# A change to a kernel

A Trainium2 kernel in Tile. Each change is traced through the code before it is run; then its result is given, and at the end why.

## The inputs

From the reference program:

~~~python
D_MODEL = 1024
BATCH = 1
SEQ = 512
DEPTH = 1
DEC_BATCH = 8
DEC_SEQ = 16
PAST_LEN = 1024
CHUNK = 64
N_MEM = 256
EPS = 1e-6
A_HEADS = 8
A_HEAD_DIM = 64
A_WIDTH = A_HEADS * A_HEAD_DIM
A_PAST_CHUNKS = 8
A_WINDOW = A_PAST_CHUNKS * CHUNK
A_BAND = A_WINDOW + CHUNK
A_MAX_REL = 128
A_N_REL = 2 * A_MAX_REL + 1
B_HEADS = 4
B_HEAD_DIM = 128
B_WIDTH = B_HEADS * B_HEAD_DIM
B_CONV = 4
C_HEADS = 16
C_HEAD_DIM = 64
C_INNER = C_HEADS * C_HEAD_DIM
C_GROUPS = 2
C_STATE = 128
C_XBC = C_INNER + 2 * C_GROUPS * C_STATE
C_CONV = 4
X_HEADS = 4
X_HEAD_DIM = D_MODEL // X_HEADS
D_FF = 2816
F_CONV = 3
IN_SPLITS = (3 * A_WIDTH, 3 * B_WIDTH, B_HEADS, B_HEADS, B_WIDTH, C_INNER, C_XBC, C_HEADS, 3 * D_MODEL)
N_IN = 3 * A_WIDTH + 3 * B_WIDTH + 2 * B_HEADS + B_WIDTH + C_INNER + C_XBC + C_HEADS + 3 * D_MODEL
kernel_name = 'hybrid_chunk_stream_encoder_step'
~~~

The reference program's inputs, by name, type and shape:

~~~text
x_prompt: float32 [1, 512, 1024]
x_sample: float32 [8, 16, 1024]
cache_attn_k: float32 [1, 8, 512, 8, 64]
cache_attn_v: float32 [1, 8, 512, 8, 64]
state_b_conv: float32 [1, 8, 3, 1536]
state_b_rec: float32 [1, 8, 4, 128, 128]
state_c_conv: float32 [1, 8, 3, 1536]
state_c_ssm: float32 [1, 8, 16, 64, 128]
state_ffn_conv: float32 [1, 8, 2, 2816]
cache_mem_k: float32 [1, 8, 256, 4, 256]
cache_mem_v: float32 [1, 8, 256, 4, 256]
mem_prompt: float32 [1, 256, 1024]
norm_mix: float32 [1, 1024]
w_in: float32 [1, 1024, 9240]
a_rel_bias: float32 [1, 257, 8]
b_conv_w: float32 [1, 4, 1536]
b_a_log: float32 [1, 4]
b_dt_bias: float32 [1, 4]
b_norm: float32 [1, 128]
c_conv_w: float32 [1, 4, 1536]
c_conv_b: float32 [1, 1536]
c_dt_bias: float32 [1, 16]
c_a_log: float32 [1, 16]
c_d: float32 [1, 16]
c_norm: float32 [1, 1024]
w_br_a: float32 [1, 512, 1024]
w_br_b: float32 [1, 512, 1024]
w_br_c: float32 [1, 1024, 1024]
w_out: float32 [1, 1024, 1024]
norm_x: float32 [1, 1024]
norm_mem: float32 [1, 1024]
wx_q: float32 [1, 1024, 1024]
wx_k: float32 [1, 1024, 1024]
wx_v: float32 [1, 1024, 1024]
wx_o: float32 [1, 1024, 1024]
norm_ffn: float32 [1, 1024]
w_up: float32 [1, 1024, 5632]
f_conv_w: float32 [1, 3, 2816]
f_conv_b: float32 [1, 2816]
w_down: float32 [1, 2816, 1024]
norm_final: float32 [1024]
~~~

## The kernel

This version passes the check below. Parts that the changes do not touch are left out, as marked.

~~~python
from contextlib import ExitStack
import concourse.bass as bass
import concourse.tile as tile
from concourse import mybir
from concourse.masks import make_identity
F32 = mybir.dt.float32
F32R = mybir.dt.float32r
I32 = mybir.dt.int32
AF = mybir.ActivationFunctionType
ALU = mybir.AluOpType
AX = mybir.AxisListType
PSUM = bass.MemoryType.PSUM
DRAM = bass.MemoryType.DRAM
P = 128
D = 1024
NK = 8
NT = 5
TOK = 640
HALF = 320
FF = 2816
NFF = 22
EPS = 1e-6
NEG = -3.0e38
FA, FS, FB, FC, FP, FX = 0.4, 0.8, 0.9, 1.5, 1.4, 0.75
NGA = 4
LS, LC, LX = 2, 2, 3
SKA = 2
MAGIC = float(0x5F3759DF)
NU = 38
NQ = 18
NW = 6
NS = 32
class Enc:
    def __init__(self, ctx, tc, I, O):
        self.tc, self.nc, self.I, self.O = tc, tc.nc, I, O
        e = ctx.enter_context
        self.cst = e(tc.tile_pool(name="cst", bufs=1))
        self.xp4 = e(tc.tile_pool(name="xp4", bufs=4))
        self.up = e(tc.tile_pool(name="up", bufs=NU))
        self.wp = e(tc.tile_pool(name="wp", bufs=NW))
        self.qp = e(tc.tile_pool(name="qp", bufs=NQ))
        self.xpp = e(tc.tile_pool(name="xpp", bufs=2))
        self.sm = e(tc.tile_pool(name="sm", bufs=NS))
        self.ps = e(tc.tile_pool(name="ps", bufs=2, space=PSUM))
        self.dr = e(tc.tile_pool(name="dr", bufs=1, space=DRAM))
        self.n = 0
        self.units, self.posts, self.done, self.credit = [], [], set(), 0.0
    def nm(self, s):
        self.n += 1
        return f"{s}{self.n}"
    def U(self, s, dt=F32, shape=(P, TOK)):
        return self.up.tile(list(shape), dt, name=self.nm(s), tag="U")
    def Q(self, s):
        return self.qp.tile([P, P], F32, name=self.nm(s), tag="Q")
    def SM(self, s, shape, dt=F32):
        return self.sm.tile(list(shape), dt, name=self.nm(s), tag="sm")
    def C(self, s, shape, dt=F32):
        return self.cst.tile(list(shape), dt, name=s, tag=s)
    def PD(self, s):
        return self.ps.tile([P, 2, 512], F32, name=self.nm(s), tag="D", bufs=2)
    def PP(self, s):
        return self.ps.tile([P, 512], F32, name=self.nm(s), tag="P", bufs=4)
    def add(self, name, gen, after=()):
        self.units.append((name, gen, set(after)))
    def tick(self):
        self.posts = [g for g in self.posts if next(g, self) is not self]
    def step(self):
        if not self.units or not self.units[0][2] <= self.done:
            return None
        name, gen, _ = self.units[0]
        for us in gen:
            return us
        while self.posts:
            self.tick()
        self.done.add(name)
        self.units.pop(0)
        return 0.0
    def pump(self, us):
        self.credit += us
        while self.credit > 0:
            c = self.step()
            if c is None:
                self.credit = 0.0
                break
            self.credit -= c
    def need(self, *names):
        for name in names:
            while name not in self.done:
                assert self.step() is not None, name
    def drive(self, gen, k=1.0):
        for us in gen:
            self.pump(us * k)
    def weave(self, *gens, lead=0):
        gens = list(gens)
        for _ in range(lead):
# ... lines 96 to 106 left out
    def fmj(self, wk, X, post, m=P, c=0, nm="fm", split=False):
        ps = self.PD(nm)
        wk = wk() if callable(wk) else wk
        n = len(wk)
        X = X() if callable(X) else X
# ... lines 112 to 122 left out
        if g is not None and next(g, self) is not self:
            self.posts.append(g)
    def tmj(self, wk, X, cb, tiles=range(NT), nm="tm", t0=0):
        wk = wk()
        n = len(wk)
        tiles = list(tiles)
        for i in range(0, len(tiles), 2):
            ps = self.PD(nm)
            pair = tiles[i:i + 2]
            for j, t in enumerate(pair):
                for k in range(n):
                    wh, wl = wk[k]
                    xh, xl = X[k]
                    s = slice((t - t0) * P, (t - t0 + 1) * P)
                    for p, (a, b) in enumerate(((xh, wh), (xl, wh), (xh, wl))):
                        self.mm(ps[:, j, :256], a[:, s], b,
                                start=(k == 0 and p == 0), stop=(k == n - 1 and p == 2))
                    if k % 2:
                        yield 0.64
            self.tick()
            cb(pair, ps)
    def load2(self, out, in_):
        self.nc.sync.dma_start(out, in_)
    def mm(self, out, lhsT, rhs, start=True, stop=True):
        self.nc.tensor.matmul(out, lhsT=lhsT, rhs=rhs, start=start, stop=stop)
    def tr(self, out, in_):
        b = in_.base_partition() if callable(in_.base_partition) else in_.base_partition
        k = in_.shape[0]
        self.nc.tensor.transpose(out, in_, self.ident[b:b + k, b:b + k])
    def tt(self, out, a, b, op, eng=None):
        (eng or self.nc.vector).tensor_tensor(out, a, b, op=op)
    def stt(self, out, a, s, b, op0, op1):
        self.nc.vector.scalar_tensor_tensor(out, a, s, b, op0=op0, op1=op1)
    def act(self, out, in_, f=AF.Copy, **kw):
        self.nc.scalar.activation(out, in_, f, **kw)
    def load(self, out, in_):
        self.nc.sync.dma_start(out, in_)
    def store(self, out, in_):
        self.nc.sync.dma_start(out, in_)
    def split(self, h, l, x, eng=None):
        self.act(h, x)
        self.tt(l, x, h.bitcast(F32), ALU.subtract, eng)
    def rsqrt(self, v_in, scale, eps, post=1.0):
        nc, n = self.nc, v_in.shape[1]
# ... lines 167 to 173 left out
        for _ in range(3):
# ... lines 175 to 180 left out
            return r
        return y
    def sumsq(self, x, acc):
        n = x.shape[1]
        junk = self.Q("junk") if n <= P else self.U("junk", shape=(P, n))
        self.act(junk[:, :n], x, AF.Square, accum_out=acc)
    def weights(self, w, c0, width, k0, nk):
        per = 1024 // P // (width // P) if width >= P else 8
        out = []
        for a in range(0, nk, per):
            n = min(per, nk - a)
            raw = self.wp.tile([P, per, width], F32, name=self.nm("raw"), tag="raw", bufs=2,
                               padded_shape=None)
            src = w[(k0 + a) * P:(k0 + a + n) * P, c0:c0 + width]
            self.load(raw[:, :n, :], src.rearrange("(k p) c -> p k c", p=P))
            out += self.split_w(raw, n, width)
        return out
    def split_w(self, raw, n, width):
        out = []
        half = max(1, raw.shape[1] // 2)
        for b in range(0, n, half):
            m = min(half, n - b)
            h = self.wp.tile([P, half, width], F32R, name=self.nm("wh"), tag="wh")
            l = self.wp.tile([P, half, width], F32R, name=self.nm("wl"), tag="wl")
            x = raw[:, b:b + m, :]
            self.act(h[:, :m, :], x)
            self.last_l = self.nc.gpsimd.tensor_tensor(l[:, :m, :], x, h[:, :m, :].bitcast(F32), op=ALU.subtract)
            out += [(h[:, i, :], l[:, i, :]) for i in range(m)]
        return out
    def setup(self):
        nc, I = self.nc, self.I
        def ones(name):
            t = self.C(name, [P, P])
            nc.gpsimd.memset(t, 1.0)
            return t
        def keep(t, pattern, base, cm, op=ALU.is_ge):
            v = t
            if len(pattern) == 2:
                v = t.rearrange("p (a b) -> p a b", b=pattern[1][1])
            nc.gpsimd.affine_select(out=v, in_=v, pattern=pattern, compare_op=op, fill=0.0,
                                    base=base, channel_multiplier=cm)
        self.one = ones("one")
        self.mi = ones("mi")
        keep(self.mi, [[1, P]], 0, -1)
        self.ms = ones("ms")
        keep(self.ms, [[-1, P]], -1, 1)
        def block(t, b):
            keep(t, [[-b, P // b], [0, b]], 0, 1)
            keep(t, [[b, P // b], [0, b]], b - 1, -1)
        self.blk = ones("blk")
        block(self.blk, 16)
        self.mi_s = self.C("mi_s", [P, P])
        self.ms_s = self.C("ms_s", [P, P])
        self.tt(self.mi_s, self.mi, self.blk, ALU.mult, nc.gpsimd)
        self.tt(self.ms_s, self.ms, self.blk, ALU.mult, nc.gpsimd)
        self.msr, self.ms_sr = self.C("msr", [P, P], F32R), self.C("ms_sr", [P, P], F32R)
        self.act(self.msr, self.ms)
        self.act(self.ms_sr, self.ms_s)
        self.lvl = []
        prev = self.ident
        for s in (1, 2, 4, 8, 16, 32, 64):
            cur = self.one
            if s < 64:
                cur = self.Q("cb")
                nc.gpsimd.memset(cur, 1.0)
                block(cur, 2 * s)
            m = self.C(f"lvl{s}", [P, P])
            self.tt(m, cur, prev, ALU.subtract, nc.gpsimd)
            self.tt(m, m, self.mi, ALU.mult, nc.gpsimd)
            self.lvl.append(m)
            prev = cur
        nc.gpsimd.tensor_scalar(self.lvl[0], self.lvl[0], -1.0, 1.0, op0=ALU.mult, op1=ALU.mult)
        self.blkc = self.C("blkc", [P, 8])
        nc.gpsimd.memset(self.blkc, 1.0)
        keep(self.blkc, [[-16, 8]], 0, 1)
        keep(self.blkc, [[16, 8]], 15, -1)
        self.par = self.C("par", [P, 2])
        v = self.blkc.rearrange("p (a c) -> p c a", c=2)
        nc.vector.tensor_reduce(self.par, v, axis=AX.X, op=ALU.add)
        va = self.Q("va")
        r = 0
        self.vcol = {}
        for name, ap in (("bcw", I["b_conv_w"][0].rearrange("i (f p) -> (i f) p", p=P)),
                         ("ccw", I["c_conv_w"][0].rearrange("i (f p) -> (i f) p", p=P)),
                         ("ccb", I["c_conv_b"].rearrange("o (f p) -> (o f) p", p=P)),
                         ("cn", I["c_norm"].rearrange("o (f p) -> (o f) p", p=P)),
                         ("bn", I["b_norm"])):
            n = ap.shape[0]
            self.load(va[r:r + n, :], ap)
            self.vcol[name] = (0, r)
            r += n
        vb = self.Q("vb")
        q = 0
        for name, ap in (("fcw", I["f_conv_w"][0].rearrange("i (f p) -> (i f) p", p=P)),
                         ("fcb", I["f_conv_b"].rearrange("o (f p) -> (o f) p", p=P))):
            n = ap.shape[0]
            self.load(vb[q:q + n, :], ap)
            self.vcol[name] = (1, q)
            q += n
        self.vec = []
        for j, (t, n) in enumerate(((va, r), (vb, q))):
            ps = self.PP("vps")
            self.tr(ps[:, :n], t[:n, :])
# ... lines 284 to 294 left out
    def vc(self, name, i):
        j, r = self.vcol[name]
        return self.vec[j][:, r + i:r + i + 1]
    def conv_states(self):
        I = self.I
        self.cstate = {}
        for key, name, nf, h in (("b", "state_b_conv", 12, 3), ("c", "state_c_conv", 12, 3),
                                 ("f", "state_ffn_conv", NFF, 2)):
            rows = 8 * h
            dst = self.C(f"st_{key}", [P, nf, rows])
            src = I[name][0].rearrange("b i c -> (b i) c")
            for f0 in range(0, nf, 4):
                n = min(4, nf - f0)
                t = self.U("cs", shape=(P, 512))
                self.load(t[:rows, :n * P], src[:, f0 * P:(f0 + n) * P])
                ps = self.PP("csp")
                for j in range(n):
                    self.tr(ps[:, j * rows:(j + 1) * rows], t[:rows, j * P:(j + 1) * P])
                self.act(dst[:, f0:f0 + n, :], ps[:, :n * rows].rearrange("p (a b) -> p a b", b=rows))
            self.cstate[key] = dst
    def rel_table(self):
        nc = self.nc
        self.relt = self.dr.tile([P, 8, 384], F32, name="relt")
        for i in range(8):
            t = self.U("rel", shape=(P, 384))
            self.load(t[:, 127:384], self.I["a_rel_rev"][i].partition_broadcast(P))
            nc.gpsimd.tensor_copy(t[:, 0:127], t[:, 127:128].broadcast_to([P, 127]))
            self.store(self.relt[:, i, :], t)
    def rel_ap(self, h, nq, c0, n):
        return bass.AP(tensor=self.relt.tensor, offset=self.relt.offset + h * 384 + 127 + c0,
                       ap=[[8 * 384 - 1, nq], [1, n]])
    def grow(self, g):
        out = []
        for j in range(2):
            t = self.U("grow", shape=(P, 512))
            self.load(t, g[j * 512:(j + 1) * 512].partition_broadcast(P))
            out.append(t)
        return out
    def XT(self, nm):
        t = [[self.xp4.tile([P, 4, TOK], F32R, name=self.nm(nm + a), tag="X", bufs=4) for _ in range(2)] for a in "hl"]
        return t, [(t[0][k // 4][:, k % 4, :], t[1][k // 4][:, k % 4, :]) for k in range(NK)]
    def token_norm(self, x, nm):
        nc = self.nc
# ... lines 338 to 350 left out
        for _ in range(3):
# ... lines 352 to 354 left out
    def norm_tile(self, x, g, nm):
        r = self.token_norm(x, nm)
        for j in range(2):
            xn = self.U("xn", shape=(P, 512))
            self.stt(xn, x[j][:, :512], r[:, 0:1], g[j], ALU.mult, ALU.mult)
            ps = self.PP("nps")
            for i in range(4):
                self.tr(ps[:, i * P:(i + 1) * P], xn[:, i * P:(i + 1) * P])
            yield j, ps.rearrange("p (a b) -> p a b", b=P)
    def norm_T(self, x, gain, nm, tiles=range(NT), to=None):
        g = gain
        (H, L), X = to or self.XT(nm)
        for t in tiles:
            s = slice(t * P, (t + 1) * P)
            for j, ps in self.norm_tile(x[t], g, nm):
                self.act(H[j][:, :, s], ps)
                self.tt(L[j][:, :, s], ps, H[j][:, :, s].bitcast(F32), ALU.subtract)
        return X
    def load_x(self, t):
        src = self.I["x_prompt"][0, t * P:(t + 1) * P] if t < 4 else \
            self.I["x_sample"].rearrange("b s d -> (b s) d")
        out = []
        for j in range(2):
            x = self.U("x", shape=(P, 512))
            self.load(x, src[:, j * 512:(j + 1) * 512])
            out.append(x)
        return out
    def conv(self, ps, key, f, hist, taps, bias, lt):
        nc = self.nc
        step = hist + 16
        base = hist + 512
        xp = self.xpp.tile([P, 688], F32, name=self.nm("xp"), tag="xp")
        nc.gpsimd.memset(xp[:, :hist], 0.0)
        smp = xp[:, base:base + 8 * step].rearrange("p (b c) -> p b c", c=step)
        nc.vector.tensor_copy(smp[:, :, :hist], self.cstate[key][:, f, :].rearrange("p (b c) -> p b c", c=hist))
        self.act(xp[:, hist:hist + HALF], ps[:, 0, :HALF])
        self.act(xp[:, hist + HALF:base], ps[:, 1, :192])
        self.act(smp[:, :, hist:], ps[:, 1, 192:HALF].rearrange("p (b c) -> p b c", c=16))
        t, i, nb = lt
        nc.gpsimd.tensor_copy(t[:, i * hist:(i + 1) * hist], xp[:, 512:512 + hist])
        nc.gpsimd.tensor_copy(
            t[:, (nb + 8 * i) * hist:(nb + 8 * i + 8) * hist].rearrange("p (b c) -> p b c", c=hist),
            xp[:, 512 + step:512 + 9 * step].rearrange("p (b c) -> p b c", c=step)[:, :, :hist])
        n = base + 8 * step - hist
        acc = self.xpp.tile([P, 688], F32, name=self.nm("xc"), tag="xc")
# ... lines 400 to 406 left out
    def silu_conv(self, ps, key, f, hist, taps, bias, lt, nm):
        ap, as_ = self.conv(ps, key, f, hist, taps, bias, lt)
        o = self.U(nm)
        os = o[:, 512:].rearrange("p (b c) -> p b c", c=16)
        self.act(o[:, :512], ap, AF.Tanh)
        self.act(os, as_, AF.Tanh)
        self.stt(o[:, :512], o[:, :512], 1.0, ap, ALU.add, ALU.mult)
        self.stt(os, os, 1.0, as_, ALU.add, ALU.mult)
        return o
    def store_conv(self, lt, cols, hist, op, os):
        t, _, nb = lt
        pt = self.PP("cst")
        self.tr(pt[:9 * hist * nb, :P], t[:, :9 * hist * nb])
        o = self.Q("cso")
        self.act(o[:9 * hist * nb, :], pt[:9 * hist * nb, :P])
        s = os[0].rearrange("b i c -> (b i) c")
        for i, c in enumerate(cols):
            self.store(op[0, 0, :, c:c + P], o[i * hist:(i + 1) * hist, :])
            self.store(s[:, c:c + P], o[(nb + 8 * i) * hist:(nb + 8 * i + 8) * hist, :])
    def decays(self, X):
        nc = self.nc
        w = self.I["w_in"][0]
        raw = self.wp.tile([P, 8, 24], F32, name="rawd", tag="raw", bufs=2)
        wv = w.rearrange("(k p) c -> p k c", p=P)
        self.load(raw[:, :, 0:8], wv[:, :, 3072:3080])
        self.load(raw[:, :, 8:24], wv[:, :, 6152:6168])
        h = self.wp.tile([P, 8, 24], F32R, name="rawdh", tag="wh")
        l = self.wp.tile([P, 8, 24], F32R, name="rawdl", tag="wl")
        self.split(h, l, raw, nc.vector)
        yield from self.fmj([(h[:, k, :], l[:, k, :]) for k in range(NK)], X, self.decays_post, m=24, nm="dps")
    def decays_post(self, ps):
# ... lines 438 to 495 left out
        self.dt = self.sp[:, :, 4:20]
    def tr5(self, src, cols=None):
        p1, p2 = self.PP("t5a"), self.PP("t5b")
        for t in range(4):
            self.tr(p1[:, t * P:(t + 1) * P], src(t))
        self.tr(p2[:, :P], src(4))
        return p1, p2
    def gdn_dense(self, h, X):
        nc = self.nc
        w = self.I["w_in"][0]
        bc3 = lambda ap, n: ap.unsqueeze(2).broadcast_to([P, n, P])
        r5 = lambda t: t.rearrange("p (a b) -> p a b", b=P)
        res = self.RB[h] = {}
        lt = self.Q("lt")
        def post(kind):
            f = kind * 4 + h
            def run(ps):
                c = self.silu_conv(ps, "b", f, 3, [self.vc("bcw", i * 12 + f) for i in range(4)], None,
                                   (lt, kind, 3), "bc")
                if kind < 2:
                    res["qk"[kind]] = c
                    if kind == 1:
                        res["kqs"] = self.U("kqs", shape=(P, 8, 2, 16))
                        res["ss"] = self.SM("bss", [P, 2 * NT])
                    nc.gpsimd.tensor_copy(res["kqs"][:, :, 1 - kind, :],
                                          c[:, 512:].rearrange("p (a b) -> p a b", b=16))
                yield
                ss = res["ss"]
                p1, p2 = self.tr5(lambda t: c[:, t * P:(t + 1) * P])
                if kind == 1:
                    o = res["kd"] = self.U("btm")
                    self.act(o[:, :512], p1)
                    self.act(o[:, 512:], p2[:, :P])
                if kind < 2:
                    for t in range(NT):
                        self.sumsq(p1[:, t * P:(t + 1) * P] if t < 4 else p2[:, :P],
                                   ss[:, kind * NT + t:kind * NT + t + 1])
                if kind == 0:
                    r = self.rsqrt(ss, 1.0, EPS)
                    sc = res["sc"] = self.SM("bsc", [P, 5, NT])
                    rq, rk = r[:, :NT], r[:, NT:]
                    self.stt(sc[:, 0, :], ss[:, NT:], EPS, rk, ALU.add, ALU.mult)
                    self.tt(sc[:, 1, :], rk, rk, ALU.mult)
                    self.tt(sc[:, 2, :], sc[:, 1, :], self.kdsc[:, :, h], ALU.mult)
                    self.tt(sc[:, 1, :], sc[:, 1, :], self.beta[:, :, h], ALU.mult)
                    nc.vector.tensor_single_scalar(sc[:, 3, :], rq, P ** -0.5, op=ALU.mult)
                    self.stt(sc[:, 4, :], rq, 1.0 / P ** 2, rq, ALU.mult, ALU.mult)
                if kind < 2:
                    return
                self.store_conv((lt, 0, 3), [j * 512 + h * P for j in range(3)], 3,
                                self.O["b_conv_prompt"], self.O["b_conv_sample"])
                sc = res["sc"]
                self.tt(r5(res["kd"]), r5(res["kd"]), bc3(sc[:, 2, :], NT), ALU.mult, nc.gpsimd)
                o = res["v"] = self.U("btm")
                self.tt(r5(o[:, :512]), r5(p1), bc3(sc[:, 0, 0:4], 4), ALU.mult)
                nc.vector.tensor_scalar(o[:, 512:], p2[:, :P], sc[:, 0, 4:5], None, op0=ALU.mult)
            return run
        def gate(ps):
            gs = self.U("gs")
            gv = gs.rearrange("p (a b) -> p a b", a=2)
            self.act(gv, ps[:, :, :HALF], AF.Tanh, scale=0.5)
            self.stt(gv, gv, 1.0, ps[:, :, :HALF], ALU.add, ALU.mult)
            res["gs"] = gs
        for kind in (1, 0, 2):
            f = kind * 4 + h
            yield from self.fmj(lambda: self.weights(w, 1536 + f * P, P, 0, NK), X, post(kind), nm="bps")
        yield from self.fmj(lambda: self.weights(w, 3080 + h * P, P, 0, NK), X, gate, nm="gps")
    def gdn_solve(self, h):
        nc = self.nc
        R = self.RB[h]
# ... lines 566 to 589 left out
        self.tt(ai[:, 512:], db[:, 512:], self.mi_s, ALU.mult, gp)
        def pair(lf, rf):
            p1, p2 = self.PP("pa"), self.PP("pb")
            for t in range(4):
                self.mm(t5(p1, t), lf(t), rf(t))
            self.mm(p2[:, :P], lf(4), rf(4))
            return p1, p2
# ... lines 597 to 606 left out
        L = self.U("L")
# ... lines 608 to 610 left out
        E = um
        self.tt(r5(E), r5(um), b5(self.lvl[0]), ALU.mult, gp)
        self.tt(r5(E), r5(E), b5(self.ident), ALU.add, gp)
        F = self.U("F")
        Y = self.U("Y")
# ... lines 616 to 642 left out
    def gdn_run(self, h):
        nc, I, O = self.nc, self.I, self.O
        gp = nc.vector
        r5 = lambda t: t.rearrange("p (a b) -> p a b", b=P)
        R = self.RB[h]
# ... lines 648 to 753 left out
    def ssd_pre(self, g, t):
        R = self.RC[g]
# ... lines 756 to 762 left out
        mi, ms = (self.mi_s, self.ms_sr) if smp else (self.mi, self.msr)
        gp = self.nc.gpsimd
        GME = (self.nc.vector, self.nc.gpsimd)
        S = R[t] = {}
# ... lines 767 to 795 left out
    def ssd_run(self, g, t):
        nc, O = self.nc, self.O
        gp = nc.vector
        R = self.RC[g]
# ... lines 800 to 806 left out
        py = self.PP("py")
# ... lines 808 to 841 left out
        nc, I, O = self.nc, self.I, self.O
# ... lines 843 to 856 left out
        src = I["state_c_ssm"][0, :, h0:h0 + 8].rearrange("b (i a) p n -> (a p) b i n", a=2)
# ... lines 858 to 895 left out
    def z_gate(self, g, X):
        w = self.I["w_in"][0]
        ys = self.ys[g]
        for q in range(2):
            def cb(pair, ps):
                n = len(pair)
                zt = self.U("zt", shape=(P, 2, 256))
                self.act(zt[:, :n, :], ps[:, :n, :256], AF.Tanh, scale=0.5)
                self.stt(zt[:, :n, :], zt[:, :n, :], 1.0, ps[:, :n, :256], ALU.add, ALU.mult)
                for j, t in enumerate(pair):
                    yv = ys[t][:, q * 256:(q + 1) * 256]
                    self.tt(yv, yv, zt[:, j, :], ALU.mult)
            yield from self.tmj(lambda: self.weights(w, 3592 + (2 * g + q) * 256, 256, 0, NK), X, cb)
    def c_norm(self, ys):
# ... lines 910 to 917 left out
        Y = []
# ... lines 919 to 935 left out
    def gates(self, X, gcol, tgs, mts):
        w = self.I["w_in"][0]
        for mt in mts:
            def run(ps):
                tg = tgs[mt] = self.U("tg")
                self.act(tg.rearrange("p (a b) -> p a b", a=2), ps[:, :, :HALF], AF.Tanh, scale=0.5)
            yield from self.fmj(lambda: self.weights(w, gcol + mt * P, P, 0, NK), X, run, nm="gps")
    def branch(self, X, Y, wbr, gcol, tgs, first):
        ahead = max(len(tgs), 1)
        yield from self.gates(X, gcol, tgs, range(len(tgs), ahead))
        Y = Y()
        nk = len(Y)
        for mt in range(NK):
            yield from self.gates(X, gcol, tgs, range(mt + ahead, min(mt + ahead + 1, NK)))
            def run(ps):
                tg = tgs.pop(mt)
                tv = tg.rearrange("p (a b) -> p a b", a=2)
                self.stt(tv, tv, 1.0, ps[:, :, :HALF], ALU.add, ALU.mult)
                if first:
                    self.m.append(tg)
                else:
                    self.tt(self.m[mt], self.m[mt], tg, ALU.add)
            if nk == 8:
                wk, c = (lambda: self.weights(wbr, mt * P, P, 0, 8)), 0
            else:
                if mt % 2 == 0:
                    pair = self.weights(wbr, mt * P, 256, 0, nk)
                wk, c = pair, (mt % 2) * P
            yield from self.fmj(wk, Y, run, c=c, nm="pps")
    def halves(self, ys):
        out = []
        for y in ys:
            h, l = self.U("yh", F32R), self.U("yl", F32R)
            self.split(h, l, y)
            out.append((h, l))
        return out
    def attn_v(self, X):
        w = self.I["w_in"][0]
        O = self.O
        V = self.V = [self.U("V", shape=(P, 512)) for _ in range(NT)]
        for c in range(2):
            def cb(pair, ps):
                for j, t in enumerate(pair):
                    self.act(V[t][:, c * 256:(c + 1) * 256], ps[:, j, :256])
            yield from self.tmj(lambda: self.weights(w, 1024 + c * 256, 256, 0, NK), X, cb)
        for t in range(4):
            self.store(O["attn_v_prompt"][0, 0].rearrange("s h d -> s (h d)")[t * P:(t + 1) * P], V[t])
        self.store(O["attn_v_sample"][0].rearrange("b s h d -> (b s) (h d)"), V[4])
    def attn_dense(self, p, X):
        nc, O = self.nc, self.O
        w = self.I["w_in"][0]
        qk = self.QK[p] = []
        if p == 0:
            self.qbd = [self.U("qbd", shape=(P, 2, 8, 32)) for _ in range(2)]
            for i in range(2):
                nc.gpsimd.memset(self.qbd[i], 0.0)
            self.ksm = self.U("ksm", shape=(P, 4, P))
        def post(j):
            def run(ps):
                t = self.U("aqk")
                self.act(t.rearrange("p (a b) -> p a b", a=2), ps[:, :, :HALF], scale=(0.125 if j == 0 else 1.0))
                qk.append(t)
                if j == 0:
                    for h in range(2):
                        nc.vector.tensor_copy(self.qbd[p // 2][64 * h:64 * h + 64, p % 2, :, 16 * h:16 * h + 16],
                                              t[64 * h:64 * h + 64, 512:].rearrange("p (a b) -> p a b", b=16))
                    return
                nc.vector.tensor_copy(self.ksm[:, p, :], t[:, 512:])
                yield
                p1, p2 = self.tr5(lambda i: t[:, i * P:(i + 1) * P])
                kt = self.U("ktm")
                self.act(kt[:, :512], p1)
                self.act(kt[:, 512:], p2[:, :P])
                dst = O["attn_k_prompt"][0, 0].rearrange("s h d -> s (h d)")[:, p * P:(p + 1) * P]
                self.store(dst.rearrange("(t p) c -> p t c", p=P), kt[:, :512].rearrange("p (t c) -> p t c", c=P))
                self.store(O["attn_k_sample"][0].rearrange("b s h d -> (b s) (h d)")[:, p * P:(p + 1) * P], kt[:, 512:])
            return run
        for j in range(2):
            yield from self.fmj(lambda: self.weights(w, j * 512 + p * P, P, 0, NK), X, post(j), nm="aps")
    def softmax(self, e, n, negm, mask=None):
        nc = self.nc
        ss = self.SM("esum", [P, 1])
        self.act(e, e, AF.Exp, bias=negm, accum_out=ss)
        rs = self.SM("ers", [P, 1])
        nc.vector.reciprocal(rs, ss)
        nc.vector.tensor_scalar(e, e, rs, None, op0=ALU.mult)
    def prompt_bias(self, p):
        nc = self.nc
        out = []
        for h in range(2):
            b = self.U("bias", shape=(P, 512))
            self.load(b[:, 256:], self.rel_ap(2 * p + h, P, 0, 256))
            nc.gpsimd.tensor_copy(b[:, 0:256], b[:, 256:257].broadcast_to([P, 256]))
            nc.vector.memset(b[0:64, 448:512], NEG)
            out.append(b)
        return out
    def attn_prompt(self):
        nc = self.nc
        V = self.V
# ... lines 1035 to 1083 left out
    def attn_sample(self):
        nc, I = self.nc, self.I
# ... lines 1086 to 1172 left out
        for b in range(8):
            yield from self.weave(*([scores(b + 1)] if b < 7 else []), out(b), lead=LS if b < 7 else 0)
    def add_proj(self, w, X, x, k0=0, nk=NK, nm="ap", tiles=range(NT), t0=0):
        for c in range(4):
            def cb(pair, ps):
                for j, t in enumerate(pair):
                    xv = x[t][c // 2][:, (c % 2) * 256:(c % 2) * 256 + 256]
                    self.tt(xv, xv, ps[:, j, :256], ALU.add)
            yield from self.tmj(lambda: self.weights(w, c * 256, 256, k0, nk), X, cb, tiles=tiles, nm=nm, t0=t0)
    def mem_norm(self):
        g = self.grow(self.I["norm_mem"][0])
        T = [[self.U("mT" + a, F32R, (P, 2, 256)) for _ in range(4)] for a in "hl"]
        for t in range(2):
            x = []
            for j in range(2):
                x.append(self.U("mx", shape=(P, 512)))
                self.load(x[j], self.I["mem_prompt"][0, t * P:(t + 1) * P, j * 512:(j + 1) * 512])
            s = slice(t * P, (t + 1) * P)
            for j, ps in self.norm_tile(x, g, "mem"):
                for i in range(2):
                    self.act(T[0][2 * j + i][:, :, s], ps[:, 2 * i:2 * i + 2, :])
                for i in range(2):
                    self.tt(T[1][2 * j + i][:, :, s], ps[:, 2 * i:2 * i + 2, :],
                            T[0][2 * j + i][:, :, s].bitcast(F32), ALU.subtract)
        self.MX = [(T[0][k // 2][:, k % 2, :], T[1][k // 2][:, k % 2, :]) for k in range(NK)]
    def mem_kv(self):
        I, O = self.I, self.O
        res = []
        for name, w in (("mem_k_prompt", I["wx_k"][0]), ("mem_v_prompt", I["wx_v"][0])):
            T = [[self.U("mkv", shape=(P, 512)) for _ in range(2)] for _ in range(2)]
            res.append(T)
            dst = O[name][0, 0].rearrange("s h d -> s (h d)")
            for c in range(4):
                def cb(pair, ps):
                    for j, t in enumerate(pair):
                        self.act(T[t][c // 2][:, (c % 2) * 256:(c % 2) * 256 + 256], ps[:, j, :256])
                        if c % 2:
                            self.store(dst[t * P:(t + 1) * P, (c // 2) * 512:(c // 2 + 1) * 512], T[t][c // 2])
                yield from self.tmj(lambda: self.weights(w, c * 256, 256, 0, NK), self.MX, cb, tiles=range(2))
            if w is I["wx_v"]:
                break
            if len(res) == 1:
                K = T
                self.KT = []
        for h in range(4):
            pt = self.PP("mkt")
            for dd in range(2):
                f = 2 * h + dd
                for kt in range(2):
                    self.tr(pt[:, dd * 256 + kt * P:dd * 256 + (kt + 1) * P],
                            K[kt][f // 4][:, (f % 4) * P:(f % 4 + 1) * P])
            o = self.U("mKT", shape=(P, 512))
            self.act(o, pt)
            self.KT.append(o)
        self.MV = res[1]
# ... lines 1228 to 1272 left out
    def cross_sample(self, b, q, OX, S):
        nc, I = self.nc, self.I
# ... lines 1275 to 1279 left out
        R = {}
        def fetch(b):
            K = S["K", b] = []
            for kt in range(2):
                k = [self.U("xck", shape=(P, 512)) for _ in range(2)]
                for i in range(2):
                    self.load2(k[i], ck[b, kt][:, i * 512:(i + 1) * 512])
                K.append(k)
        def scores():
            if b == 0:
                fetch(0)
            K = S["K", b]
# ... lines 1292 to 1358 left out
    def ffn(self, x, X):
        I, O = self.I, self.O
        wu, wd = I["w_up"][0], I["w_down"][0]
        lt = None
        for f0, n in ((0, 8), (8, 8), (16, 6)):
            H = []
            for f in range(f0, f0 + n):
                nb = 4 if f < 20 else 2
                if f % 4 == 0:
                    lt = self.Q("lt")
                s = []
                def gate(ps, f=f, lt=lt, nb=nb, s=s):
                    s.append(self.silu_conv(ps, "f", f, 2, [self.vc("fcw", i * NFF + f) for i in range(3)],
                                            self.vc("fcb", f), (lt, f % 4, nb), "fs"))
                    yield
                    if f % 4 == nb - 1:
                        self.store_conv((lt, 0, nb), [(f - f % 4 + i) * P for i in range(nb)], 2,
                                        O["ffn_conv_prompt"], O["ffn_conv_sample"])
                def up(ps, s=s):
                    t = s[0]
                    sv = t.rearrange("p (a b) -> p a b", a=2)
                    self.tt(sv, sv, ps[:, :, :HALF], ALU.mult)
                    h, l = self.U("hh", F32R), self.U("hl", F32R)
                    self.split(h, l, t)
                    H.append((h, l))
                first = f == 0
                yield from self.fmj(lambda: self.weights(wu, FF + f * P, P, 0, NK), X, gate, nm="fps", split=first)
                yield from self.fmj(lambda: self.weights(wu, f * P, P, 0, NK), X, up, nm="ups", split=first)
            yield from self.add_proj(wd, H, x, k0=f0, nk=n, nm="dn")
    def final(self, x):
        O = self.O
        g = self.grow(self.I["norm_final"])
        for t in range(NT):
            r = self.token_norm(x[t], "fin")
            dst = O["y_prompt"][0, t * P:(t + 1) * P] if t < 4 else O["y_sample"].rearrange("b s d -> (b s) d")
            for j in range(2):
                self.stt(x[t][j], x[t][j], r[:, 0:1], g[j], ALU.mult, ALU.mult)
                self.store(dst[:, j * 512:(j + 1) * 512], x[t][j])
    def run(self):
        I = self.I
        all_ = lambda gen: [None for _ in gen]
        x0 = [self.load_x(0)]
        g = self.grow(I["norm_mix"][0])
        x0 += [self.load_x(t) for t in range(1, NT)]
        self.ident = self.C("ident", [P, P])
        make_identity(self.nc, self.ident)
        X = self.norm_T(x0, g, "xT")
        self.m, self.YA, self.V = [], [], None
        self.QK, self.RB, self.RC, self.YB = {}, {}, {}, {}
        self.ys = [[None] * NT for _ in range(2)]
        w3 = 6168
        self.add("V", self.attn_v(X))
        self.add("A0", self.attn_dense(0, X))
        self.need("V")
        with self.tc.issue_after(self.last_l.ins):
            self.setup()
        self.rel_table()
        self.add("dec", self.decays(X))
        for p in range(1, 4):
            self.add(f"A{p}", self.attn_dense(p, X))
        self.need("A0", "dec")
        self.conv_states()
        self.add("G0", self.gdn_dense(0, X))
        self.add("G1", self.gdn_dense(1, X))
        ta, tb, tc = {}, {}, {}
        self.add("GA", self.gates(X, w3, ta, range(NGA)))
        self.add("BA", self.branch(X, lambda: self.halves(self.YA), I["w_br_a"][0], w3, ta, True), after=("A",))
        self.add("G2", self.gdn_dense(2, X))
        self.add("G3", self.gdn_dense(3, X))
        self.add("S0", self.ssd_dense(0, X))
        self.add("BB", self.branch(X, lambda: self.halves([self.YB[h] for h in range(4)]), I["w_br_b"][0],
                                   w3 + 1024, tb, False), after=("B",))
        self.add("S1", self.ssd_dense(1, X))
        self.add("Z0", self.z_gate(0, X), after=("C0",))
# ... lines 1433 to 1455 left out
        self.add("GC", self.gates(X, w3 + 2048, tc, range(2)))
        self.add("BC", self.branch(X, lambda: self.c_norm(self.ys), I["w_br_c"][0], w3 + 2048, tc, False))
        self.need("BC")
        M = []
        for mt in range(NK):
            h, l = self.U("mh", F32R), self.U("ml", F32R)
            self.act(h, self.m[mt], scale=0.5)
            self.stt(l, self.m[mt], 0.5, h.bitcast(F32), ALU.mult, ALU.subtract)
            M.append((h, l))
        x = [self.load_x(t) for t in range(NT)]
        self.mem_norm()
        all_(self.add_proj(I["w_out"][0], M, x))
        self.add("MK", self.mem_kv())
        X = self.norm_T(x, self.grow(I["norm_x"][0]), "cT")
        self.need("MK")
        q = []
        def q_dense(f):
            def run(ps):
                t = self.U("xq")
                self.act(t.rearrange("p (a b) -> p a b", a=2), ps[:, :, :HALF], scale=0.0625)
                q.append(t)
            yield from self.fmj(lambda: self.weights(I["wx_q"][0], f * P, P, 0, NK), X, run, nm="qps")
        for f in range(NK):
            self.add(f"q{f}", q_dense(f))
        _, OX = self.XT("ox")
        OS = [[self.U("os" + a, F32R, (P, 4, P)) for _ in range(2)] for a in "hl"]
        OS = [(OS[0][k // 4][:, k % 4, :], OS[1][k // 4][:, k % 4, :]) for k in range(NK)]
        S = {}
        self.add("WP", self.add_proj(I["wx_o"][0], OX, x, tiles=range(4)), after=("XP",))
        cur = None
        for i in range(12):
            if i < 4:
                self.need(f"q{2 * i}", f"q{2 * i + 1}")
                nxt = self.cross_prompt(i, q, OX)
            else:
                nxt = self.cross_sample(i - 4, q, OS, S)
            self.drive(self.weave(nxt[0], *([cur[1]] if cur else []), lead=LX if i > 4 else 1))
            cur = nxt
            if i == 4:
                self.done.add("XP")
        self.drive(cur[1])
        self.need("WP")
        self.add("WS", self.add_proj(I["wx_o"][0], OS, x, tiles=(4,), t0=4))
        to = self.XT("fT")
        g = self.grow(I["norm_ffn"][0])
        X = self.norm_T(x, g, "fT", range(4), to)
        self.need("WS")
        self.norm_T(x, g, "fT", (4,), to)
        all_(self.ffn(x, X))
        self.final(x)
_INS = ['x_prompt', 'x_sample', 'cache_attn_k', 'cache_attn_v', 'state_b_conv', 'state_b_rec', 'state_c_conv',
        'state_c_ssm', 'state_ffn_conv', 'cache_mem_k', 'cache_mem_v', 'mem_prompt', 'norm_mix', 'w_in',
        'a_rel_rev', 'b_conv_w', 'b_a_log', 'b_dt_bias', 'b_norm', 'c_conv_w', 'c_conv_b', 'c_dt_bias',
        'c_a_log', 'c_d', 'c_norm', 'w_br_a', 'w_br_b', 'w_br_c', 'w_out', 'norm_x', 'norm_mem', 'wx_q', 'wx_k',
        'wx_v', 'wx_o', 'norm_ffn', 'w_up', 'f_conv_w', 'f_conv_b', 'w_down', 'norm_final']
_OUTS = [
    ("y_prompt", (1, 512, 1024)), ("y_sample", (8, 16, 1024)),
    ("attn_k_prompt", (1, 1, 512, 8, 64)), ("attn_v_prompt", (1, 1, 512, 8, 64)),
    ("b_conv_prompt", (1, 1, 3, 1536)), ("b_rec_prompt", (1, 1, 4, 128, 128)),
    ("c_conv_prompt", (1, 1, 3, 1536)), ("c_ssm_prompt", (1, 1, 16, 64, 128)),
    ("ffn_conv_prompt", (1, 1, 2, 2816)),
    ("mem_k_prompt", (1, 1, 256, 4, 256)), ("mem_v_prompt", (1, 1, 256, 4, 256)),
    ("attn_k_sample", (1, 8, 16, 8, 64)), ("attn_v_sample", (1, 8, 16, 8, 64)),
    ("b_conv_sample", (1, 8, 3, 1536)), ("b_rec_sample", (1, 8, 4, 128, 128)),
    ("c_conv_sample", (1, 8, 3, 1536)), ("c_ssm_sample", (1, 8, 16, 64, 128)),
    ("ffn_conv_sample", (1, 8, 2, 2816)),
]
def build(tc, I, O):
    with ExitStack() as ctx:
        Enc(ctx, tc, I, O).run()
def kernel(**inputs):
# ... lines 1527 to 1534 left out
    arrays, I, O = {}, {}, {}
    for name in _INS:
        a = _np.ascontiguousarray(inputs[name])
        arrays[f"in_{name}_dram"] = a
        I[name] = nc.dram_tensor(f"in_{name}_dram", a.shape, _mybir.dt.from_np(a.dtype), kind="ExternalInput").ap()
    for i, (name, shape) in enumerate(_OUTS):
        O[name] = nc.dram_tensor(f"out_{i}_dram", shape, F32, kind="ExternalOutput").ap()
# ... lines 1542 to 1546 left out
~~~

## The check

Each version is built for the chip and then run in the instruction-level simulator with its race detector on. The run must end, and the outputs must be finite and agree with the reference within bounds. A version can fail by a data race, a semaphore race, a deadlock, NaN or inf, wrong values, a read of memory that it has not written, or a refusal by the build. The simulator fills memory that was never written with NaN and refuses most reads of bytes that still belong to an earlier tile. Tile gives a tile its slot at its first write; tiles of one tag take their slots in the order in which the code first writes them, while other ready work may be reordered; a deadlock over slots is found when the kernel is built.

## Change 1, to the kernel above

~~~diff
--- before.py
+++ after.py
@@ -184,58 +184,68 @@
         n = x.shape[1]
         junk = self.Q("junk") if n <= P else self.U("junk", shape=(P, n))
         self.act(junk[:, :n], x, AF.Square, accum_out=acc)
-    def weights(self, w, c0, width, k0, nk):
-        per = 1024 // P // (width // P) if width >= P else 8
+    def weights(self, w, c0, width, k0, nk, engs=None):
+        per = 8 * P // width
         out = []
         for a in range(0, nk, per):
             n = min(per, nk - a)
-            raw = self.wp.tile([P, per, width], F32, name=self.nm("raw"), tag="raw", bufs=2,
-                               padded_shape=None)
-            src = w[(k0 + a) * P:(k0 + a + n) * P, c0:c0 + width]
-            self.load(raw[:, :n, :], src.rearrange("(k p) c -> p k c", p=P))
-            out += self.split_w(raw, n, width)
+            out += self.split_w(self.raw(w, c0, width, k0 + a, n), n, width, engs)
         return out
-    def split_w(self, raw, n, width):
+    def raw(self, w, c0, width, k0, n):
+        raw = self.wp.tile([P, 8 * P // width, width], F32, name=self.nm("raw"), tag="raw", bufs=2)
+        src = w[k0 * P:(k0 + n) * P, c0:c0 + width]
+        self.load(raw[:, :n, :], src.rearrange("(k p) c -> p k c", p=P))
+        return raw
+    def split_w(self, raw, n, width, engs=None, loose=False):
         out = []
-        half = max(1, raw.shape[1] // 2)
+        half = raw.shape[1] // 2
         for b in range(0, n, half):
             m = min(half, n - b)
-            h = self.wp.tile([P, half, width], F32R, name=self.nm("wh"), tag="wh")
-            l = self.wp.tile([P, half, width], F32R, name=self.nm("wl"), tag="wl")
+            h, l = ((self.U("w" + a, F32R, (P, half, width)) if loose else
+                     self.wp.tile([P, half, width], F32R, name=self.nm("w" + a), tag="w" + a)) for a in "hl")
             x = raw[:, b:b + m, :]
             self.act(h[:, :m, :], x)
-            self.last_l = self.nc.gpsimd.tensor_tensor(l[:, :m, :], x, h[:, :m, :].bitcast(F32), op=ALU.subtract)
+            eng = engs[b // half] if engs else self.nc.gpsimd
+            self.tt(l[:, :m, :], x, h[:, :m, :].bitcast(F32), ALU.subtract, eng)
             out += [(h[:, i, :], l[:, i, :]) for i in range(m)]
         return out
-    def setup(self):
-        nc, I = self.nc, self.I
-        def ones(name):
-            t = self.C(name, [P, P])
-            nc.gpsimd.memset(t, 1.0)
-            return t
-        def keep(t, pattern, base, cm, op=ALU.is_ge):
-            v = t
-            if len(pattern) == 2:
-                v = t.rearrange("p (a b) -> p a b", b=pattern[1][1])
-            nc.gpsimd.affine_select(out=v, in_=v, pattern=pattern, compare_op=op, fill=0.0,
-                                    base=base, channel_multiplier=cm)
-        self.one = ones("one")
-        self.mi = ones("mi")
-        keep(self.mi, [[1, P]], 0, -1)
-        self.ms = ones("ms")
-        keep(self.ms, [[-1, P]], -1, 1)
-        def block(t, b):
-            keep(t, [[-b, P // b], [0, b]], 0, 1)
-            keep(t, [[b, P // b], [0, b]], b - 1, -1)
-        self.blk = ones("blk")
-        block(self.blk, 16)
+    def ones(self, name):
+        t = self.C(name, [P, P])
+        self.nc.gpsimd.memset(t, 1.0)
+        return t
+    def keep(self, t, pattern, base, cm):
+        v = t
+        if len(pattern) == 2:
+            v = t.rearrange("p (a b) -> p a b", b=pattern[1][1])
+        self.nc.gpsimd.affine_select(out=v, in_=v, pattern=pattern, compare_op=ALU.is_ge, fill=0.0,
+                                     base=base, channel_multiplier=cm)
+    def block(self, t, b):
+        self.keep(t, [[-b, P // b], [0, b]], 0, 1)
+        self.keep(t, [[b, P // b], [0, b]], b - 1, -1)
+    def masks(self):
+        nc = self.nc
+        self.one = self.ones("one")
+        self.mi = self.ones("mi")
+        self.keep(self.mi, [[1, P]], 0, -1)
+        self.ms = self.ones("ms")
+        self.keep(self.ms, [[-1, P]], -1, 1)
+        self.blk = self.ones("blk")
+        self.block(self.blk, 16)
         self.mi_s = self.C("mi_s", [P, P])
         self.ms_s = self.C("ms_s", [P, P])
         self.tt(self.mi_s, self.mi, self.blk, ALU.mult, nc.gpsimd)
         self.tt(self.ms_s, self.ms, self.blk, ALU.mult, nc.gpsimd)
+        self.blkc = self.C("blkc", [P, 8])
+        nc.gpsimd.memset(self.blkc, 1.0)
+        self.keep(self.blkc, [[-16, 8]], 0, 1)
+        self.keep(self.blkc, [[16, 8]], 15, -1)
+    def levels(self):
+        nc = self.nc
         self.msr, self.ms_sr = self.C("msr", [P, P], F32R), self.C("ms_sr", [P, P], F32R)
         self.act(self.msr, self.ms)
         self.act(self.ms_sr, self.ms_s)
+        self.par = self.C("par", [P, 2])
+        nc.vector.tensor_reduce(self.par, self.blkc.rearrange("p (a c) -> p c a", c=2), axis=AX.X, op=ALU.add)
         self.lvl = []
         prev = self.ident
         for s in (1, 2, 4, 8, 16, 32, 64):
@@ -243,20 +253,15 @@
             if s < 64:
                 cur = self.Q("cb")
                 nc.gpsimd.memset(cur, 1.0)
-                block(cur, 2 * s)
+                self.block(cur, 2 * s)
             m = self.C(f"lvl{s}", [P, P])
             self.tt(m, cur, prev, ALU.subtract, nc.gpsimd)
             self.tt(m, m, self.mi, ALU.mult, nc.gpsimd)
             self.lvl.append(m)
             prev = cur
         nc.gpsimd.tensor_scalar(self.lvl[0], self.lvl[0], -1.0, 1.0, op0=ALU.mult, op1=ALU.mult)
-        self.blkc = self.C("blkc", [P, 8])
-        nc.gpsimd.memset(self.blkc, 1.0)
-        keep(self.blkc, [[-16, 8]], 0, 1)
-        keep(self.blkc, [[16, 8]], 15, -1)
-        self.par = self.C("par", [P, 2])
-        v = self.blkc.rearrange("p (a c) -> p c a", c=2)
-        nc.vector.tensor_reduce(self.par, v, axis=AX.X, op=ALU.add)
+    def params(self):
+        nc, I = self.nc, self.I
         va = self.Q("va")
         r = 0
         self.vcol = {}
@@ -313,13 +318,11 @@
                 self.act(dst[:, f0:f0 + n, :], ps[:, :n * rows].rearrange("p (a b) -> p a b", b=rows))
             self.cstate[key] = dst
     def rel_table(self):
-        nc = self.nc
         self.relt = self.dr.tile([P, 8, 384], F32, name="relt")
-        for i in range(8):
-            t = self.U("rel", shape=(P, 384))
-            self.load(t[:, 127:384], self.I["a_rel_rev"][i].partition_broadcast(P))
-            nc.gpsimd.tensor_copy(t[:, 0:127], t[:, 127:128].broadcast_to([P, 127]))
-            self.store(self.relt[:, i, :], t)
+        t = self.U("rel", shape=(8, 384))
+        self.load(t[:, 127:384], self.I["a_rel_rev"])
+        self.nc.vector.tensor_copy(t[:, 0:127], t[:, 127:128].broadcast_to([8, 127]))
+        self.store(self.relt.rearrange("q h c -> h q c"), t.unsqueeze(1).broadcast_to([8, P, 384]))
     def rel_ap(self, h, nq, c0, n):
         return bass.AP(tensor=self.relt.tensor, offset=self.relt.offset + h * 384 + 127 + c0,
                        ap=[[8 * 384 - 1, nq], [1, n]])
@@ -363,13 +366,14 @@
             yield j, ps.rearrange("p (a b) -> p a b", b=P)
     def norm_T(self, x, gain, nm, tiles=range(NT), to=None):
         g = gain
-        (H, L), X = to or self.XT(nm)
+        to = to or self.XT(nm)
+        (H, L), X = to
         for t in tiles:
             s = slice(t * P, (t + 1) * P)
             for j, ps in self.norm_tile(x[t], g, nm):
                 self.act(H[j][:, :, s], ps)
                 self.tt(L[j][:, :, s], ps, H[j][:, :, s].bitcast(F32), ALU.subtract)
-        return X
+        return to
     def load_x(self, t):
         src = self.I["x_prompt"][0, t * P:(t + 1) * P] if t < 4 else \
             self.I["x_sample"].rearrange("b s d -> (b s) d")
@@ -969,18 +973,18 @@
             self.split(h, l, y)
             out.append((h, l))
         return out
-    def attn_v(self, X):
-        w = self.I["w_in"][0]
+    def attn_v(self, X, wks):
         O = self.O
         V = self.V = [self.U("V", shape=(P, 512)) for _ in range(NT)]
-        for c in range(2):
-            def cb(pair, ps):
-                for j, t in enumerate(pair):
-                    self.act(V[t][:, c * 256:(c + 1) * 256], ps[:, j, :256])
-            yield from self.tmj(lambda: self.weights(w, 1024 + c * 256, 256, 0, NK), X, cb)
-        for t in range(4):
-            self.store(O["attn_v_prompt"][0, 0].rearrange("s h d -> s (h d)")[t * P:(t + 1) * P], V[t])
-        self.store(O["attn_v_sample"][0].rearrange("b s h d -> (b s) (h d)"), V[4])
+        for pair in ((0, 1), (2, 3), (4,)):
+            for c in range(2):
+                def cb(pair, ps):
+                    for j, t in enumerate(pair):
+                        self.act(V[t][:, c * 256:(c + 1) * 256], ps[:, j, :256])
+                yield from self.tmj(lambda: wks[c], X, cb, tiles=pair)
+            for t in pair:
+                self.store(O["attn_v_prompt"][0, 0].rearrange("s h d -> s (h d)")[t * P:(t + 1) * P] if t < 4 else
+                           O["attn_v_sample"][0].rearrange("b s h d -> (b s) (h d)"), V[t])
     def attn_dense(self, p, X):
         nc, O = self.nc, self.O
         w = self.I["w_in"][0]
@@ -1399,25 +1403,35 @@
         all_ = lambda gen: [None for _ in gen]
         x0 = [self.load_x(0)]
         g = self.grow(I["norm_mix"][0])
-        x0 += [self.load_x(t) for t in range(1, NT)]
+        w = I["w_in"][0]
+        raws = [self.raw(w, 1024, 256, 4 * a, 4) for a in range(2)]
+        x0 += [self.load_x(t) for t in (1, 2)]
         self.ident = self.C("ident", [P, P])
         make_identity(self.nc, self.ident)
-        X = self.norm_T(x0, g, "xT")
+        self.masks()
+        X = self.norm_T(x0, g, "xT", (0, 1, 2))
+        wv = [[], []]
+        for c in range(2):
+            for a in range(2):
+                wv[c] += self.split_w(raws[a] if c == 0 else self.raw(w, 1280, 256, 4 * a, 4), 4, 256, loose=c == 0)
+        x0 += [self.load_x(t) for t in (3, 4)]
+        self.norm_T(x0, g, "xT", (3, 4), X)
+        X = X[1]
         self.m, self.YA, self.V = [], [], None
         self.QK, self.RB, self.RC, self.YB = {}, {}, {}, {}
         self.ys = [[None] * NT for _ in range(2)]
         w3 = 6168
-        self.add("V", self.attn_v(X))
+        self.add("V", self.attn_v(X, wv))
         self.add("A0", self.attn_dense(0, X))
         self.need("V")
-        with self.tc.issue_after(self.last_l.ins):
-            self.setup()
+        self.params()
         self.rel_table()
         self.add("dec", self.decays(X))
         for p in range(1, 4):
             self.add(f"A{p}", self.attn_dense(p, X))
         self.need("A0", "dec")
         self.conv_states()
+        self.levels()
         self.add("G0", self.gdn_dense(0, X))
         self.add("G1", self.gdn_dense(1, X))
         ta, tb, tc = {}, {}, {}
@@ -1466,7 +1480,7 @@
         self.mem_norm()
         all_(self.add_proj(I["w_out"][0], M, x))
         self.add("MK", self.mem_kv())
-        X = self.norm_T(x, self.grow(I["norm_x"][0]), "cT")
+        _, X = self.norm_T(x, self.grow(I["norm_x"][0]), "cT")
         self.need("MK")
         q = []
         def q_dense(f):
@@ -1498,7 +1512,7 @@
         self.add("WS", self.add_proj(I["wx_o"][0], OS, x, tiles=(4,), t0=4))
         to = self.XT("fT")
         g = self.grow(I["norm_ffn"][0])
-        X = self.norm_T(x, g, "fT", range(4), to)
+        _, X = self.norm_T(x, g, "fT", range(4), to)
         self.need("WS")
         self.norm_T(x, g, "fT", (4,), to)
         all_(self.ffn(x, X))
~~~

### Trace

1. Hunks in order.
- `weights`/`raw`/`split_w`: `per = 8 * P // width`; load moved to `raw`; new `engs` and `loose`; tags raw (2 slots), wh/wl (6 each), or U (38) when loose; `last_l` gone.
- `setup` becomes `ones`, `keep`, `block`, `masks`, `levels`, `params`; constants in `cst`, `cb`/`va`/`vb` in Q.
- `rel_table`: one [8, 384] U tile, one load, a VectorE copy, one store into DRAM `relt`.
- `norm_T` returns the pair `to` instead of X.
- `attn_v`: weights passed in, loop by tile pair, then by column half.
- `run`: V weights prefetched, norms cut into (0,1,2) and (3,4), `masks` early, `params` after V, `levels` after `conv_states`, `issue_after` removed.

2. Does the new `per` change shapes? Width 128: old 1024//128//1 = 8, new 8. Width 256: 4 and 4. Width 512: 2 and 2. Raw stays 1024 floats per partition, 4 KiB. `half = raw.shape[1] // 2` gives 4, 2, 1, so `range(0, n, half)` never has a zero step at these widths. For nk=22-type remainders, such as n=6 at width 256, the pieces are a=0 (4) and a=4 (2), each cut by `m = min(half, n - b)`. Unchanged. The tag string `"w" + a` for a in "hl" is still "wh"/"wl", which `decays` also uses.

3. Unpacking `h, l = (... for a in "hl")` yields exactly two tiles. Both have shape (P, half, width) in F32R; for the loose case 2·256·4 = 2048 B fits a U slot of 2560 B. ScalarE writes h, GpSimd writes l from raw and h, all in SBUF: legal, no PSUM operand. `engs` is None in every printed call, so GpSimd stays the subtractor.

4. Do the prefetched V weights hold the right data? `raw(w, 1024, 256, 4 * a, 4)`: a=0 loads rows 0..511, a=1 rows 512..1023, columns 1024..1279. `split_w(..., 4, 256)` gives b=0 and b=2, two k entries each; two raws make 8 entries, k = 0..7. For c=1 the columns are 1280..1535. `wv[c] +=` keeps the k order, and `tmj` takes `n = len(wk)` = 8, with X of 8 entries.

5. Slots for raw: raws[0], raws[1] are the first two writes. The third load (c=1, a=0) needs raws[0] freed. Its readers are two ScalarE copies and two GpSimd subtracts, already emitted by `split_w(raws[0]...)`, writing U tiles. The fourth needs raws[1], likewise split before it. No reader of raws[0] depends on the third load. Could the sync queue block it? Loads of x1 and x2 are emitted before the third raw, and the norms of tiles 0..2, which precede the splits in ScalarE code order, need only x0..x2 and g. x3 and x4 come later and nothing earlier waits for them. No cycle.

6. Slots for wh/wl: c=1 takes 4 of 6 of each. They free after the last matmul of V. The next user, A0, takes 2 per call (width 128, half 4), so it gets the spare 2, then waits for V's matmuls, which precede it. `step` works only on `units[0]`, so V ends before A0 starts. Closed.

7. U slots: held across the norms are g (2), loose weights (8), x of unfinished tiles (at most 6 at first, then 4), transient xn, and V (5). A sum with all of these is 2+8+10+5 = 25, plus transient xn and whatever `token_norm` (left out) takes per tile. Each x and xn is freed by work emitted before later first writes, and the loose weights are freed by V matmuls that need V[0..4] slots at most. 38 leaves room.

8. Loop closure in `attn_v`: `lambda: wks[c]` and `cb` capture c. `yield from` exhausts `tmj` inside the iteration, and `cb` is called in it, so c is right. Trips: (0,1) with c=0, c=1; (2,3); (4,) where `ps[:, 0, :256]` only is written and only j=0 read. Each matmul group starts with k=0, p=0 and ends at k=7, p=2 before j=1's `start`; per `PD` each j is its own 2 KiB bank. V[t] has both halves written before its store. Output slices match the former ones, t=4 to the sample output.

9. `norm_T`: XT returns `t, list`, and `(H, L), X = to` unpacks it. First call writes columns 0..383, the second, with `X` the pair, columns 384..639; `X = X[1]` follows. x0 is extended to index 4 before the second call. The two other callers take `_, X`; the `fT` second call ignores the result. All 640 columns are written before `attn_v`.

10. `rel_table`. The old `[i].partition_broadcast` for i in 0..7 into 257 columns fixes the source as 8×257; the new load writes t[0:8, 127:384]. VectorE fills 0..126 from column 127, so all 384 columns are written before the store. Source `t.unsqueeze(1).broadcast_to([8, P, 384])` has steps partition, 0, 1; destination `q h c -> h q c` has steps 384, 3072, 1. Hence relt[q,h,c] = t[h,c], as the eight stores gave. Is the repeated source legal? The Trainium skill's DMA page allows a source to repeat and forbids a destination that names an element twice; here 8·128·384 distinct elements. The partition is dim 0 and the zero step stays in its row. Descriptors: 1024 runs of 1536 B, far below 65,535 per engine. The readers through `rel_ap` still name `relt.tensor` with the same offset, and Tile generates their wait.

11. Mask order: `mi`, `ms`, `blk`, `mi_s`, `ms_s`, `blkc`, `one` are written in `masks`, before any unit. `levels` reads `ident`, `one`, `mi`, `ms`, `ms_s`, `blkc`, all earlier. Its products `lvl`, `msr`, `ms_sr` are read in `gdn_solve` and `ssd_pre`, and `par` in `ssd_sample` and `cross_sample`, all of which `run` drives after `levels()`. Question: does `decays_post` read one of them, since "dec" ends before `levels()`? Its body is left out, so this stays unsettled; nothing printed there names them. The printed `attn_dense` reads none. `params` fills `vcol`/`vec` before "dec" and before the first `conv`; it defines `nc, I`. Its tail (part of lines 284 to 294) is left out.

12. Removed `issue_after`: it was a queue-order edge for scheduling. The mask producers on GpSimd and their consumers on other engines are still tracked by tile accesses, so no wait goes with it. `last_l` has no remaining printed reader.

13. Weighing: no printed line gives a race, a stuck slot, an unwritten read or a wrong index. The riskiest new access is the zero-step store of `t` into `relt`, closed by `self.relt.rearrange("q h c -> h q c")` naming every element once with the matching h. The residue is hidden readers of `levels` constants in `decays_post`. The forecast is a pass.

Verdict before the run: it passes the check (chance of passing: 83 in 100).

### Result

The version passed the check.

## Why change 1 passed

A near version deadlocked:

~~~text
DeadlockException: Deadlock detected!
Tile xp536_2413 (needed by I-2414, InstMemset from kernel.py::391) is waiting for a slot of tag 'xp' of pool 'xpp' (bufs=2); all of that tag's slots are held by xp436_2048, xp490_2235.
Tile wh62_272 (needed by I-274, InstActivation from kernel.py::157) is waiting for a slot of tag 'wh' of pool 'wp' (bufs=6); all of that tag's slots are held by wh48_244, wh50_248, wh52_252, wh54_256, wh57_262, wh59_266.
Tile raw119_730 (needed by I-731, InstDMACopy from kernel.py::159) is waiting for a slot of tag 'raw' of pool 'wp' (bufs=2); all of that tag's slots are held by raw112_667, raw61_270.
[cut]
~~~

From that version to this one:

~~~diff
--- before.py
+++ after.py
@@ -197,11 +197,11 @@
         self.load(raw[:, :n, :], src.rearrange("(k p) c -> p k c", p=P))
         return raw
-    def split_w(self, raw, n, width, engs=None):
+    def split_w(self, raw, n, width, engs=None, loose=False):
         out = []
         half = raw.shape[1] // 2
         for b in range(0, n, half):
             m = min(half, n - b)
-            h = self.wp.tile([P, half, width], F32R, name=self.nm("wh"), tag="wh")
-            l = self.wp.tile([P, half, width], F32R, name=self.nm("wl"), tag="wl")
+            h, l = ((self.U("w" + a, F32R, (P, half, width)) if loose else
+                     self.wp.tile([P, half, width], F32R, name=self.nm("w" + a), tag="w" + a)) for a in "hl")
             x = raw[:, b:b + m, :]
             self.act(h[:, :m, :], x)
@@ -982,5 +982,5 @@
                     for j, t in enumerate(pair):
                         self.act(V[t][:, c * 256:(c + 1) * 256], ps[:, j, :256])
-                yield from self.tmj(lambda: wks[c] if pair != (4,) else wks.pop(0), X, cb, tiles=pair)
+                yield from self.tmj(lambda: wks[c], X, cb, tiles=pair)
             for t in pair:
                 self.store(O["attn_v_prompt"][0, 0].rearrange("s h d -> s (h d)")[t * P:(t + 1) * P] if t < 4 else
@@ -1411,8 +1411,8 @@
         self.masks()
         X = self.norm_T(x0, g, "xT", (0, 1, 2))
-        wv = [[]]
-        while raws:
-            wv[0] += self.split_w(raws.pop(0), 4, 256)
-        wv.append(self.weights(w, 1280, 256, 0, NK))
+        wv = [[], []]
+        for c in range(2):
+            for a in range(2):
+                wv[c] += self.split_w(raws[a] if c == 0 else self.raw(w, 1280, 256, 4 * a, 4), 4, 256, loose=c == 0)
         x0 += [self.load_x(t) for t in (3, 4)]
         self.norm_T(x0, g, "xT", (3, 4), X)
~~~

The tightest place is the six-slot tag `wh` during the prefetch of the V weights. Each column half has two raws, and each raw splits into two `wh` tiles, so two halves need eight. `attn_v` reads both halves in every tile pair, so the c=0 tiles stay live until pair (4,), whose matmuls follow those of pair (0, 1) with c=1.

The near version put all eight on `wh`. Its message shows this: `wh62_272` waits while `wh48_244`, `wh50_248`, `wh52_252`, `wh54_256` (the c=0 half) and `wh57_262`, `wh59_266` (the first raw of c=1) hold all six. `wh62` carries weights for pair (0, 1), c=1; the holders are released only after later pairs, which queue behind it for the two `D` slots. Likely the waits on `raw119_730`, with `raw61_270` still to be split, and on `xp536_2413` are downstream.

The passing version writes `loose=c == 0`, and `split_w` then takes c=0 from `self.U(...)`: eight of 38 U slots for its h and l tiles. Only four `wh` and four `wl` remain for c=1, below six. The deciding rule, that a tile waits for a free slot of its tag, comes from the code's `bufs=NW` and the message.

The trace in hindsight. The forecast was right. Step 6 decided it: "c=1 takes 4 of 6 of each" is the true count, and V's matmuls come before A0 in the unit queue. Step 7 covers the other side, counting the eight loose tiles within 38 slots. Step 13 named the `relt` store as the riskiest access; the near version's run points to `wh` instead.

Step 7 rested on the left-out `token_norm` for its transient slots, and step 11 on the left-out `decays_post` and the tail of `params`. The pass settles these for the simulator: the build found slots for everything, and no early read of a `levels` constant stopped the run. Nothing was run on a chip.

To carry over. When weights are prefetched and kept across a loop that reads all of them in every trip, count the simultaneously live tiles per tag against `bufs`, and check whether the first trip needs a tile that can only get its slot after the last trip.
